# A change to a kernel

A Trainium2 kernel in raw Bass for eight cores. Each change is traced through the code before it is run; then its result is given, and at the end why.

## The inputs

From the reference program:

~~~python
D_MODEL = 1024
BATCH = 8
SEQ = 4096
DEPTH = 1
CHUNK = 64
N_LEFT_CHUNKS = 8
BAND = (N_LEFT_CHUNKS + 1) * CHUNK
D_MIX = D_MODEL
D_ATTN = D_MIX // 2
HEAD_DIM = 64
N_HEADS = D_ATTN // HEAD_DIM
D_POOL = D_MIX - D_ATTN
POOL_WINDOWS = (2, 4, 8, 16)
N_POOL_GROUPS = len(POOL_WINDOWS)
POOL_GROUP_DIM = D_POOL // N_POOL_GROUPS
REL_CLIP = 128
N_REL = 2 * REL_CLIP + 1
D_FF = 2816
D_IN = 3 * D_ATTN + D_POOL
EPS = 1e-6
NEG_INF = -1e30
def setup_inputs(seed: int = 0) -> dict:
    key = jax.random.key(seed)
    ks = jax.random.split(key, 20)
    f32 = jnp.float32
    L = DEPTH
    def nrm(k, shape, fan_in):
        return jax.random.normal(k, shape, f32) * fan_in ** -0.5
    def gain(k, shape):
        return 1.0 + 0.1 * jax.random.normal(k, shape, f32)
    return {
        "x": jax.random.normal(ks[0], (BATCH, SEQ, D_MODEL), f32),
        "ffn1_norm": gain(ks[1], (L, D_MODEL)),
        "ffn1_w_gate": nrm(ks[2], (L, D_MODEL, D_FF), D_MODEL),
        "ffn1_w_up": nrm(ks[3], (L, D_MODEL, D_FF), D_MODEL),
        "ffn1_w_down": nrm(ks[4], (L, D_FF, D_MODEL), D_FF),
        "mix_norm": gain(ks[5], (L, D_MODEL)),
        "w_in": nrm(ks[6], (L, D_MODEL, D_IN), D_MODEL),
        "q_norm": gain(ks[7], (L, HEAD_DIM)),
        "k_norm": gain(ks[8], (L, HEAD_DIM)),
        "rel_bias": 0.5 * jax.random.normal(ks[9], (L, N_HEADS, N_REL), f32),
        "pool_w": nrm(ks[10], (L, N_POOL_GROUPS, POOL_GROUP_DIM, POOL_GROUP_DIM), POOL_GROUP_DIM),
        "pool_scale": gain(ks[11], (L, D_POOL)),
        "w_out": nrm(ks[12], (L, D_MIX, D_MODEL), D_MIX),
        "ffn2_norm": gain(ks[13], (L, D_MODEL)),
        "ffn2_w_gate": nrm(ks[14], (L, D_MODEL, D_FF), D_MODEL),
        "ffn2_w_up": nrm(ks[15], (L, D_MODEL, D_FF), D_MODEL),
        "ffn2_w_down": nrm(ks[16], (L, D_FF, D_MODEL), D_FF),
        "final_norm": gain(ks[17], (L, D_MODEL)),
    }
~~~

## The kernel

This version passes the check below. Parts that the changes do not touch are left out, as marked.

~~~python
import numpy as np
from contextlib import ExitStack
import concourse.bass as bass
import concourse.mybir as mybir
from concourse.bass_utils import run_bass_kernel_spmd
F32 = mybir.dt.float32
BF16 = mybir.dt.bfloat16
ALU = mybir.AluOpType
AF = mybir.ActivationFunctionType
AX = mybir.AxisListType
D = 1024
DFF = 2816
NFC = DFF // 128
NDC = D // 128
T = 512
NR = 5
EPS = 1e-6
POOL_W = (2, 4, 8, 16)
G1, GM, G2, GF, QG, KG, PSC = 0, 8, 16, 24, 32, 33, 34
GCOL = {"N1": G1, "NM": GM, "N2": G2, "NF": GF}
MASKED = -30000.0
N_REL = 257
COLS = {"g1": 4096, "d1": 2816, "in": 4096, "out": 4096, "g2": 4096, "d2": 2816}
HELD = 6
def stages(NT):
    out = [dict(kind="NX", norm=("N1", 0))]
    out.append(dict(kind="GU", f=1, t=0, fin=[], sq=[(("N1", 1), 10)]))
    out.append(dict(kind="D", f=1, t=0, norm=("N1", 1)))
    out.append(dict(kind="GU", f=1, t=1, fin=[(("NM", 0), 2)], sq=[]))
    out.append(dict(kind="P", t=0, norm=None))
    out.append(dict(kind="DA", f=1, t=1, a=0, norm=None, hold=True))
    out.append(dict(kind="W", t=0))
    out.append(dict(kind="DT", f=1, t=1, norm=("N2", 0)))
    for i in range(1, NT):
        more = i + 1 < NT
        fin, sq = [(("NM", i), 2)], [(("N1", i + 1), 10)] if more else []
        if i == 1:
            fin, sq = [(("NM", 1), 9)], [(("NM", 1), 0), (("N1", 2), 13)]
        out.append(dict(kind="GU", f=2, t=i - 1, fin=fin, sq=sq))
        out.append(dict(kind="P", t=i, norm=("N1", i + 1) if more else None))
        out.append(dict(kind="DA", f=2, t=i - 1, a=i, norm=("N1", i + 1) if more else None, hold=not more))
        if more:
            out.append(dict(kind="GU", f=1, t=i + 1, fin=[(("NF", i - 1), 2)], sq=[]))
            out.append(dict(kind="W", t=i))
            out.append(dict(kind="D", f=1, t=i + 1, norm=("N2", i)))
        else:
            out.append(dict(kind="W", t=i))
            out.append(dict(kind="DT", f=2, t=i - 1, norm=("N2", i)))
            out.append(dict(kind="GU", f=2, t=i, fin=[(("NF", i - 1), 9)], sq=[(("NF", i - 1), 0)]))
            out.append(dict(kind="D", f=2, t=i, norm=None))
    out.append(dict(kind="NX", norm=("NF", NT - 1)))
    return out
def build_program(S):
    NT = S // T
    nc = bass.Bass("TRN2", target_bir_lowering=False, dynamic_dma_scratch_size=8192)
    dt = nc.dram_tensor
    x_h = dt("x", [NT, 128, NDC * T], F32, kind="ExternalInput").ap()
# ... lines 58 to 71 left out
    y_h = dt("y", [NT, 128, NDC * T], F32, kind="ExternalOutput").ap()
    plan = stages(NT)
    norm_no, h_slot, h_reader = {}, {}, {}
    gu_no, d_no = {}, {}
    units, first_unit = [], {}
    n_gu = n_d = 0
    for s_, st_ in enumerate(plan):
        k = st_["kind"]
        first_unit[s_] = len(units)
# ... lines 81 to 83 left out
            gu_no[s_] = n_gu
            n_gu += 1
            units += [("g%d" % st_["f"], u) for u in range(11)]
            for nm, _ in st_["sq"]:
                norm_no[nm] = len(norm_no)
            h_reader[("N1" if st_["f"] == 1 else "N2", st_["t"])] = ("GU", gu_no[s_])
        if k in ("D", "DA"):
            d_no[s_] = n_d
            n_d += 1
            held = k == "DA" and st_["hold"]
            units += [("d%d" % st_["f"], u) for u in range(HELD if held else 8)]
            if not held:
                norm_no[("NM" if st_["f"] == 1 else "NF", st_["t"])] = len(norm_no)
# ... lines 97 to 105 left out
    h_before, last = {}, {}
    for nm in sorted((n for n in norm_no if n[0] != "NF"), key=norm_no.get):
        h_slot[nm] = len(h_slot) % 2
        h_before[nm] = last.get(h_slot[nm])
        last[h_slot[nm]] = nm
    landed = {n: 16 * (n // NR + 1) for n in range(len(units))}
    whole = [st_["norm"] for st_ in plan if st_["kind"] in ("NX", "DT")]
    def whole_before(q):
        return sum(norm_no[nm] < q for nm in whole)
    def a_units(i):
        return 16 if i == 0 else 20
    def a_base(i):
        return 0 if i == 0 else 16 + 20 * (i - 1)
    def a_unit(i, n):
        per = a_units(i) // 4
        return n // per, (4, 0, 1, 2, 3)[n % per]
    def pair_end(i, n):
        return n % (a_units(i) // 4) == a_units(i) // 4 - 1
    def steps(i):
        per = a_units(i) // 4
        parts = [(0, 1), (2, 3)] if per == 4 else [(0, 1), (2, 3), (4,)]
        units_ = [tuple(per * hp + u for u in part) for hp in range(4) for part in parts]
        sizes = {0: (18, 11), NT - 1: (14, 8, 7)}.get(i, (20, 12, 8))
        out = [(7, units_[0], ())]
        for k, weigh in enumerate(units_):
            out.append((sizes[k % len(parts)], units_[k + 1] if k + 1 < len(units_) else (), weigh))
        out.append(((HELD if i in (0, NT - 1) else 8) * NFC - sum(o[0] for o in out), (), ()))
        return out
    def chunks_done(i, k):
        g = [o[0] for o in steps(i)]
        return range(sum(g[:k]) // NFC, sum(g[:k + 1]) // NFC)
    with ExitStack() as es:
        E = es.enter_context
        sb = lambda name, shape, dtype: E(nc.sbuf_tensor(name, shape, dtype))
        wr = sb("wr", [128, NR, 4096], BF16)
        xt = sb("xt", [128, 3, NDC, T], F32)
        hT = sb("hT", [128, 2, NDC, T], BF16)
        hid = sb("hid", [128, NFC, T], BF16)
        kT = sb("kT", [128, 4, 2 * T], BF16)
        V = sb("V", [128, 8, 4, 3, 64], BF16)
        qn = sb("qn", [128, 4, T], BF16)
        tab = sb("tab", [128, 8, 320], F32)
        PT = sb("PT", [128, 4, 2, T], BF16)
# ... lines 149 to 154 left out
        nsq = sb("nsq", [128, 2, T], F32)
        nacc = sb("nacc", [128, 2, T], F32)
        split = sb("split", [128, 3, T], BF16)
        onesb = sb("onesb", [128, 128], BF16)
        rstd = sb("rstd", [128, 2, T], F32)
        sq = sb("sq", [128, 2, T], BF16)
        rr = sb("rr", [128, 2, T], F32)
        prm = sb("prm_s", [128, 48], F32)
        epsc = sb("epsc", [128, 2], F32)
        onesf = sb("onesf", [128, 128], F32)
        bdiag = sb("bdiag", [128, 128], BF16)
        poolw = sb("poolw_s", [128, 4, 128], BF16)
        invc = sb("invc_s", [128, 4, 16], F32)
        gd = sb("gd", [128, 8], F32)
        ps = E(nc.psum_tensor("ps", [128, 4096], F32))
        rows = xt[:, 2].rearrange("p c t -> p (c t)")[:, 0:136 + 8 * N_REL]
        sem = lambda name: E(nc.semaphore(name))
        s_prm, s_c, s_c16 = sem("prm"), sem("const"), sem("const16")
        s_w0 = sem("w0_first")
        s_w = [sem(f"w{s}") for s in range(NR)]
        s_x0 = [sem(f"x0_{c}") for c in range(4)]
        s_x = [sem(f"x{b}") for b in range(3)]
        s_y = [sem(f"y{b}") for b in range(3)]
        p_gate, p_up, p_down = sem("p_gate"), sem("p_up"), sem("p_down")
# ... lines 179 to 182 left out
        a_nsq, a_nln, a_rstd = sem("a_nsq"), sem("a_nln"), sem("a_rstd")
        v_set, v_guard = sem("v_set"), sem("v_guard")
        g_set = sem("g_set")
        v_hid, v_res, v_mres = sem("v_hid"), sem("v_res"), sem("v_mres")
        v_add, v_h, v_split = sem("v_add"), sem("v_h"), sem("v_split")
        v_tree, v_dT, v_qk, v_bias, v_o = sem("v_tree"), sem("v_dT"), sem("v_qk"), sem("v_bias"), sem("v_o")
        block = E(nc.Block())
        bank = lambda b: ps[:, b * 512:(b + 1) * 512]
        SETUP = 5
        TREE = (2, 3, 4, 5)
        def wslot(n, cols):
            return wr[:, n % NR, 0:cols]
        def w_sem(n):
            return s_w[n % NR]
        def freed(n):
            s_ = max(s for s in first_unit if first_unit[s] <= n and plan[s]["kind"] not in ("NX",))
            st_, k = plan[s_], n - first_unit[s_]
            if st_["kind"] == "GU":
                return p_up, 22 * gu_no[s_] + 2 * k + 2
            if st_["kind"] in ("D", "DA"):
                return p_down, 8 * d_no[s_] + k + 1
            if st_["kind"] == "DT":
                return p_down, 8 * d_no[s_] + HELD + k + 1
            if st_["kind"] == "P":
                return ((p_u, 4 * st_["t"] + 4), (p_qk, 8 * st_["t"] + 4), (p_qk, 8 * st_["t"] + 8),
                        (p_v, 4 * st_["t"] + 4))[k]
            return p_out, 8 * st_["t"] + 4 * k + 4
        def h_done(nm):
            kind, k = h_reader[nm]
            return (p_up, 22 * k + 22) if kind == "GU" else (p_v, 4 * k + 4)
        def tensor_program(e):
            def token_sums(nm):
                q = norm_no[nm]
                if q >= 1:
                    e.wait_ge(a_nln, q)
                if nm in whole:
                    e.wait_ge(v_add, 7 * q + 7)
                    e.matmul(bank(7), lhsT=onesf[:], rhs=nacc[:, q % 2, :], start=True, stop=True).then_inc(p_sum, 1)
                else:
                    for k in range(3):
                        e.wait_ge(v_split, 5 * (q - whole_before(q)) + (1, 3, 5)[k])
                        ins = e.matmul(bank(7), lhsT=onesb[:], rhs=split[:, k, :], start=(k == 0), stop=(k == 2))
                    ins.then_inc(p_sum, 1)
            def gate_up(s_, st_):
                g, n0 = gu_no[s_], first_unit[s_]
                nm = ("N1" if st_["f"] == 1 else "N2", st_["t"])
                h, q = hT[:, h_slot[nm]], norm_no[nm]
                before = plan[s_ - 1]["kind"]
                if before not in ("NX", "DT"):
                    e.wait_ge(v_h, 8 * q + 8)
                prev_d = [d for s, d in d_no.items() if s < s_]
                prev_a = [p["a"] for p in plan[:s_] if p["kind"] == "DA"]
                j0 = 0
                if before == "NX":
                    w = wslot(n0, 4096).rearrange("p (m c f) -> p m c f", m=2, c=NDC)
                    e.wait_ge(s_w0, 16)
                    for c in range(NDC):
                        if c == NDC // 2:
                            e.wait_ge(w_sem(n0), landed[n0])
                        e.wait_ge(v_h, 8 * q + c + 1)
                        for j in range(2):
                            ins = e.matmul(bank(j), lhsT=w[:, 0, c, j * 128:j * 128 + 128], rhs=h[:, c, :], start=(c == 0),
                                           stop=(c == NDC - 1))
                            if c == NDC - 1:
                                ins.then_inc(p_gate, 1)
                            ins = e.matmul(bank(2 + j), lhsT=w[:, 1, c, j * 128:j * 128 + 128], rhs=h[:, c, :],
                                           start=(c == 0), stop=(c == NDC - 1))
                            if c == NDC - 1:
                                ins.then_inc(p_up, 1)
                    j0 = 2
                for j in range(j0, NFC):
                    n = n0 + j // 2
                    w = wslot(n, 4096).rearrange("p (m c f) -> p m c f", m=2, c=NDC)
                    lo = (j % 2) * 128
                    if j >= 2:
                        e.wait_ge(a_silu, 22 * g + j - 1)
                    elif prev_d:
                        e.wait_ge(v_res, 8 * max(prev_d) + 7 + j)
                    if j % 2 == 0:
                        e.wait_ge(w_sem(n), landed[n])
                    for c in range(NDC):
                        if j == 0 and before == "DT":
                            e.wait_ge(v_h, 8 * q + c + 1)
                        ins = e.matmul(bank(j % 2), lhsT=w[:, 0, c, lo:lo + 128], rhs=h[:, c, :], start=(c == 0),
                                       stop=(c == NDC - 1))
                    ins.then_inc(p_gate, 1)
                    if j >= 2:
                        e.wait_ge(v_hid, 22 * g + j - 1)
                    elif prev_a:
                        e.wait_ge(v_o, 8 * max(prev_a) + 7 + j)
                    for c in range(NDC):
                        ins = e.matmul(bank(2 + j % 2), lhsT=w[:, 1, c, lo:lo + 128], rhs=h[:, c, :], start=(c == 0),
                                       stop=(c == NDC - 1))
                    ins.then_inc(p_up, 1)
                    for fin, j1 in st_["fin"]:
                        if j == j1:
                            token_sums(fin)
            def down_mm(s_, m):
                dc, fc = divmod(m, NFC)
                n = first_unit[s_] + (dc - HELD if plan[s_]["kind"] == "DT" else dc)
                w = wslot(n, 2816).rearrange("p (c f) -> p c f", f=128)
                if fc == 0:
                    e.wait_ge(w_sem(n), landed[n])
                    if dc >= 2:
                        e.wait_ge(v_res, 8 * d_no[s_] + dc - 1)
                if dc == 0:
                    g = max(gu_no[s] for s in gu_no if s < s_)
                    if fc == 0:
                        e.wait_ge(a_silu, 22 * g + 22)
                    e.wait_ge(v_hid, 22 * g + fc + 1)
                ins = e.matmul(bank(dc % 2), lhsT=w[:, fc, :], rhs=hid[:, fc, :], start=(fc == 0), stop=(fc == NFC - 1))
                if fc == NFC - 1:
                    ins.then_inc(p_down, 1)
            def down(s_, st_):
                for m in range(8 * NFC):
                    down_mm(s_, m)
                    if m == NFC + 10 and st_["norm"] is not None:
                        token_sums(st_["norm"])
            def down_held(s_, st_):
                for m in range(HELD * NFC, 8 * NFC):
                    down_mm(s_, m)
                    if m == HELD * NFC + 14:
                        token_sums(st_["norm"])
            def projections(s_, st_):
                i, n0 = st_["t"], first_unit[s_]
# ... lines 308 to 311 left out
                h = hT[:, h_slot[nm]]
                e.wait_ge(v_h, 8 * norm_no[nm] + 8)
                g = max(gu_no[s] for s in gu_no if s < s_)
                for fu in range(4):
                    n = n0
                    w = wslot(n, 4096).rearrange("p (k c f) -> p k c f", k=4, c=NDC)
                    if fu == 0:
                        e.wait_ge(w_sem(n), landed[n])
                    if fu >= 2:
                        e.wait_ge(a_u, 4 * i + fu - 1)
# ... lines 322 to 331 left out
                def head_sums(r):
                    if r >= 2:
                        e.wait_ge(a_ln, 8 * i + r - 1)
                    elif r == 1 and st_["norm"] is not None:
                        e.wait_ge(a_nln, norm_no[st_["norm"]] + 1)
                    e.wait_ge(a_sq, 8 * i + r + 1)
                    e.matmul(bank(6 + r % 2), lhsT=bdiag[:], rhs=sq[:, r % 2, :], start=True, stop=True).then_inc(p_ones, 1)
# ... lines 339 to 367 left out
            def pooled(i, g):
                if g >= 2:
                    e.wait_ge(a_pool, 4 * i + g - 1)
                else:
                    e.wait_ge(a_ln, 8 * i + 7 + g)
                e.wait_ge(v_dT, 4 * i + g + 1)
                e.matmul(bank(6 + g % 2), lhsT=poolw[:, g, :], rhs=apT[:, 4 + g, :], start=True, stop=True).then_inc(p_pool, 1)
            def score_blocks(i, b):
                own, prev = i % 2, (i + 1) % 2
                if b == 4:
                    return [(own, 0, 0, 512)]
                if b == 3:
                    return [(prev, 3, 0, 512)]
                out = [(own, b + 1, (b + 1) * 128, 512)]
                return out if i == 0 else [(prev, b, 0, (b + 1) * 128)] + out
# ... lines 383 to 426 left out
            def out_projection(s_, st_):
                i, n0 = st_["t"], first_unit[s_]
                e.wait_ge(v_o, 8 * i + 6)
                e.wait_ge(a_pool, 4 * i + 4)
                def out_mm(dc, fc, first, last):
                    w = wslot(n0 + dc // 4, 4096).rearrange("p (k c f) -> p k c f", k=4, c=8)
                    ins = e.matmul(bank(4 + dc % 3), lhsT=w[:, dc % 4, fc, :], rhs=apT[:, fc, :], start=first, stop=last)
                    if last:
                        ins.then_inc(p_out, 1)
                e.wait_ge(w_sem(n0), landed[n0])
                for dc in range(2):
                    for fc in (4, 5, 6, 7, 0, 1, 2):
                        out_mm(dc, fc, fc == 4, False)
                e.wait_ge(v_o, 8 * i + 8)
                for dc in range(2):
                    out_mm(dc, 3, False, True)
                for dc in range(2, NDC):
                    if dc == 4:
                        e.wait_ge(w_sem(n0 + 1), landed[n0 + 1])
                    if dc >= 3:
                        e.wait_ge(v_mres, 8 * i + dc - 2)
                    for fc in range(8):
                        out_mm(dc, fc, fc == 0, fc == 7)
            e.wait_ge(v_set, 3)
            for s_, st_ in enumerate(plan):
                if st_["kind"] == "NX":
                    token_sums(st_["norm"])
                elif st_["kind"] == "GU":
                    gate_up(s_, st_)
                elif st_["kind"] == "D":
                    down(s_, st_)
                elif st_["kind"] == "DT":
                    down_held(s_, st_)
                elif st_["kind"] == "P":
                    projections(s_, st_)
                elif st_["kind"] == "DA":
                    down_attention(s_, st_)
                else:
                    out_projection(s_, st_)
        def scalar_program(e):
            def square(nm, c):
                q, t = norm_no[nm], nm[1]
                if c == 0:
                    if q >= 2:
                        e.wait_ge(p_sum, q - 1)
                    dst = nacc[:, q % 2, :]
                else:
                    m = 7 * q + c - 1
                    if m >= 2:
                        e.wait_ge(v_add, m - 1)
                    dst = nsq[:, m % 2, :]
                e.activation(out=dst, in_=xt[:, t % 3, c, :], func=AF.Square).then_inc(a_nsq, 1)
            def root(nm):
                q = norm_no[nm]
                e.wait_ge(p_sum, q + 1)
                if q >= 2:
                    e.wait_ge(v_h, 8 * (q - 1))
                e.activation(out=rstd[:, q % 2, :], in_=bank(7), func=AF.Ln, scale=1.0 / D,
                             bias=epsc[:, 0:1]).then_inc(a_nln, 1)
                e.wait_ge(a_nln, q + 1)
                e.activation(out=rstd[:, q % 2, :], in_=rstd[:, q % 2, :], func=AF.Exp, scale=-0.5).then_inc(a_rstd, 1)
            def gate_up(s_, st_):
                g = gu_no[s_]
                for j in range(NFC):
                    e.wait_ge(p_gate, 22 * g + j + 1)
                    if 22 * g + j >= 2:
                        e.wait_ge(v_hid, 22 * g + j - 1)
                    e.activation(out=sg[:, j % 2, :], in_=bank(j % 2), func=AF.Silu).then_inc(a_silu, 1)
                    for nm, j1 in st_["fin"]:
                        if j == j1 + 2:
                            root(nm)
                    for nm, j1 in st_["sq"]:
                        if j == j1 and nm[0] == "N1":
                            e.wait_ge(s_x[nm[1] % 3], 16 * (nm[1] // 3 + (nm[1] % 3 != 0)))
                        if j1 <= j < j1 + NDC:
                            square(nm, j - j1)
            def down_held(s_, st_):
                root(st_["norm"])
            def square_chunk(s_, st_, dc):
                e.wait_ge(v_res, 8 * d_no[s_] + dc + 1)
                square(("NM" if st_["f"] == 1 else "NF", st_["t"]), dc)
            def down(s_, st_):
                if st_["f"] == 2:
                    e.activation(out=epsc[:, 1:2], in_=epsc[:, 0:1], func=AF.Ln)
                for dc in range(NDC):
                    square_chunk(s_, st_, dc)
                    if dc == 0 and st_["norm"] is not None:
                        root(st_["norm"])
            def projections(s_, st_):
                i = st_["t"]
                for fu in range(4):
                    e.wait_ge(p_u, 4 * i + fu + 1)
                    if 4 * i + fu >= 2:
                        e.wait_ge(v_dT, 4 * i + fu - 1)
                    e.activation(out=ub[:, fu % 2, 16:16 + T], in_=bank(4 + fu % 2), func=AF.Copy).then_inc(a_u, 1)
                    if fu == 0 and st_["norm"] is not None:
                        root(st_["norm"])
                def head_root(r):
                    n = 8 * i + r
                    e.wait_ge(p_ones, n + 1)
                    if r >= 2:
                        e.wait_ge(v_qk, n - 1)
                    elif i > 0:
                        e.wait_ge(v_o, 8 * i)
                    e.activation(out=rr[:, r % 2, :], in_=bank(6 + r % 2), func=AF.Ln, scale=1.0 / 64,
                                 bias=epsc[:, 0:1]).then_inc(a_ln, 1)
                    e.wait_ge(a_ln, n + 1)
                    e.activation(out=rr[:, r % 2, :], in_=rr[:, r % 2, :], func=AF.Exp, scale=-0.5).then_inc(a_rr, 1)
                def values(ts):
                    e.wait_ge(p_v, 4 * i + ts + 1)
                    e.activation(out=V[:, 4 * (i % 2) + ts, :, 0:3:2, :],
                                 in_=bank(4 + ts % 2).rearrange("p (a e d) -> p a e d", a=4, e=2),
                                 func=AF.Copy).then_inc(a_v, 1)
                def pooled(g):
                    e.wait_ge(p_pool, 4 * i + g + 1)
                    e.activation(out=apT[:, 4 + g, :], in_=bank(6 + g % 2), func=AF.Copy,
                                 scale=prm[:, PSC + g:PSC + g + 1]).then_inc(a_pool, 1)
                for fq in range(8):
                    e.wait_ge(p_qk, 8 * i + fq + 1)
                    if 8 * i + fq >= 2:
                        e.wait_ge(p_ones, 8 * i + fq - 1)
                    e.activation(out=sq[:, fq % 2, :], in_=bank(fq % 4), func=AF.Square).then_inc(a_sq, 1)
                    if fq >= 1:
                        head_root(fq - 1)
                values(0)
                head_root(7)
                for ts in range(1, 4):
                    values(ts)
                    pooled(ts - 1)
                pooled(3)
            def exp_scores(i, n):
                hp, b = a_unit(i, n)
                k = a_base(i) + n
                e.wait_ge(v_bias, k + 1)
                if k >= 4:
                    e.wait_ge(p_pv, k - 3)
                lo = (b + 1) * 128 if i == 0 and b < 3 else 0
                pair = ps[:, (4 + 2 * (n % 2)) * 512:(6 + 2 * (n % 2)) * 512].rearrange("p (e t) -> p e t", e=2)
                e.activation(out=PT[:, n % 4, :, lo:T], in_=pair[:, :, lo:T], func=AF.Exp, scale=0.125,
                             bias=gd[:, 7:8]).then_inc(a_exp, 1)
# ... lines 567 to 587 left out
            def out_projection(s_, st_):
                i = st_["t"]
                for dc in range(NDC):
                    e.wait_ge(v_mres, 8 * i + dc + 1)
                    square(("N2", i), dc)
            e.wait_ge(v_set, 1)
            for s_, st_ in enumerate(plan):
                if st_["kind"] == "NX":
                    if s_ == 0:
                        for c in range(NDC):
                            if c % 2 == 0:
                                e.wait_ge(s_x0[c // 2], 16)
                            square(("N1", 0), c)
                    root(st_["norm"])
                elif st_["kind"] == "GU":
                    gate_up(s_, st_)
                elif st_["kind"] == "D":
                    down(s_, st_)
                elif st_["kind"] == "DT":
                    down_held(s_, st_)
                elif st_["kind"] == "P":
                    if st_["t"] == 0:
                        e.wait_ge(s_prm, 16)
                        e.wait_ge(v_guard, 9)
                    projections(s_, st_)
# ... lines 613 to 616 left out
        def vector_program(e):
            def add_square(nm, c):
                if c == 0:
                    return
                q = norm_no[nm]
                m = 7 * q + c - 1
                e.wait_ge(a_nsq, 8 * q + c + 1)
                if c >= 2:
                    e.wait_ge(v_add, m)
                e.tensor_tensor(out=nacc[:, q % 2, :], in0=nacc[:, q % 2, :], in1=nsq[:, m % 2, :],
                                op=ALU.add).then_inc(v_add, 1)
                if c == NDC - 1 and nm not in whole:
                    parts(q)
# ... lines 630 to 640 left out
            def normed(nm, c):
                q, t = norm_no[nm], nm[1]
                col = GCOL[nm[0]] + c
                if c == 0:
                    e.wait_ge(a_rstd, q + 1)
                    if nm[0] != "NF" and h_before[nm] is not None:
                        done, val = h_done(h_before[nm])
                        e.wait_ge(done, val)
                src = xt[:, t % 3, c, :]
                dst = src if nm[0] == "NF" else hT[:, h_slot[nm], c, :]
                e.scalar_tensor_tensor(out=dst, in0=src, scalar=prm[:, col:col + 1], in1=rstd[:, q % 2, :], op0=ALU.mult,
                                       op1=ALU.mult).then_inc(v_h, 1)
            def gate_up(s_, st_):
                g = gu_no[s_]
                prev_d = [d for s, d in d_no.items() if s < s_]
                for j in range(NFC):
                    e.wait_ge(p_up, 22 * g + j + 1)
                    e.wait_ge(a_silu, 22 * g + j + 1)
                    if j == 0 and prev_d:
                        e.wait_ge(p_down, 8 * max(prev_d) + 8)
                    e.tensor_tensor(out=hid[:, j, :], in0=sg[:, j % 2, :], in1=bank(2 + j % 2), op=ALU.mult).then_inc(v_hid, 1)
                    for nm, j1 in st_["fin"]:
                        if j1 + 3 <= j < j1 + 7:
                            normed(nm, 2 * (j - j1 - 3))
                            normed(nm, 2 * (j - j1 - 3) + 1)
                    for nm, j1 in st_["sq"]:
                        if j1 <= j < j1 + NDC:
                            add_square(nm, j - j1)
                    if s_ == 3 and j >= 18:
                        table_part(j - 18)
            def table_part(k):
# ... lines 672 to 690 left out
                else:
# ... lines 692 to 700 left out
                    e.tensor_scalar(out=gd[:, 6:7], in0=gd[:, 5:6], scalar1=-1.0, scalar2=60.0, op0=ALU.mult,
                                    op1=ALU.add).then_inc(v_guard, 1)
                    e.wait_ge(v_guard, 8)
                    e.tensor_scalar(out=gd[:, 7:8], in0=gd[:, 6:7], scalar1=0.0, scalar2=None,
                                    op0=ALU.min).then_inc(v_guard, 1)
            def down_held(s_, st_):
                for c in range(NDC):
                    normed(st_["norm"], c)
                    if c == 3:
                        residual(s_, st_, HELD)
                residual(s_, st_, HELD + 1)
            def residual(s_, st_, dc):
                e.wait_ge(p_down, 8 * d_no[s_] + dc + 1)
                xs = xt[:, st_["t"] % 3, dc, :]
                e.scalar_tensor_tensor(out=xs, in0=bank(dc % 2), scalar=0.5, in1=xs, op0=ALU.mult,
                                       op1=ALU.add).then_inc(v_res, 1)
            def down(s_, st_):
                nm = ("NM" if st_["f"] == 1 else "NF", st_["t"])
                for dc in range(NDC):
                    residual(s_, st_, dc)
                    if st_["norm"] is not None and 2 <= dc < 6:
                        normed(st_["norm"], 2 * (dc - 2))
                        normed(st_["norm"], 2 * (dc - 2) + 1)
                    add_square(nm, dc)
            def window_means(i, g):
                W_ = 16 + T
                A, B = ptmp[:, 0, :], ptmp[:, 1, :]
                U = ub[:, g % 2, :]
                t0 = sum(TREE[k] + 2 for k in range(g)) + 22 * i + (2 * g if i == 0 else 8)
                if t0 > 0:
                    e.wait_ge(v_tree, t0)
                e.tensor_copy(out=U[:, 0:16], in_=tails[:, g, :]).then_inc(v_tree, 1)
                e.wait_ge(a_u, 4 * i + g + 1)
                e.wait_ge(v_tree, t0 + 1)
                e.tensor_copy(out=tails[:, g, :], in_=U[:, T:T + 16]).then_inc(v_tree, 1)
                e.tensor_tensor(out=A[:, 1:W_], in0=U[:, 1:W_], in1=U[:, 0:W_ - 1], op=ALU.add).then_inc(v_tree, 1)
                Sx = A
                t0 += 3
                if g >= 1:
                    e.wait_ge(v_tree, t0)
                    e.tensor_tensor(out=B[:, 3:W_], in0=A[:, 3:W_], in1=A[:, 1:W_ - 2], op=ALU.add).then_inc(v_tree, 1)
                    Sx = B
                if g >= 2:
                    e.wait_ge(v_tree, t0 + 1)
                    e.tensor_tensor(out=A[:, 7:W_], in0=B[:, 7:W_], in1=B[:, 3:W_ - 4], op=ALU.add).then_inc(v_tree, 1)
                    Sx = A
                if g >= 3:
                    e.wait_ge(v_tree, t0 + 2)
                    e.tensor_tensor(out=B[:, 15:W_], in0=A[:, 15:W_], in1=A[:, 7:W_ - 8], op=ALU.add).then_inc(v_tree, 1)
                    Sx = B
                t0 += g
                e.wait_ge(v_tree, t0)
                dst = apT[:, 4 + g, :]
                if i == 0:
                    e.tensor_tensor(out=ptmp2[:], in0=Sx[:, 16:32], in1=invc[:, g, :], op=ALU.mult).then_inc(v_tree, 1)
                    e.wait_ge(v_tree, t0 + 1)
                    e.tensor_tensor(out=dst[:, 0:16], in0=ptmp2[:], in1=U[:, 16:32], op=ALU.subtract).then_inc(v_tree, 1)
                    t0 += 2
                lo = 16 if i == 0 else 0
                e.scalar_tensor_tensor(out=dst[:, lo:T], in0=Sx[:, 16 + lo:W_], scalar=1.0 / POOL_W[g],
                                       in1=U[:, 16 + lo:W_], op0=ALU.mult, op1=ALU.subtract).then_inc(v_tree, 1)
                e.wait_ge(v_tree, t0 + 1)
                e.engine_nop().then_inc(v_dT, 1)
            def projections(s_, st_):
                i = st_["t"]
                for g in range(3):
                    window_means(i, g)
                for fq in range(8):
                    if fq == 4:
                        window_means(i, 3)
                    e.wait_ge(a_rr, 8 * i + fq + 1)
                    pb = bank(fq % 4)
                    dst = qn[:, fq, :] if fq < 4 else kT[:, fq - 4, (i % 2) * T:(i % 2) * T + T]
                    gain = prm[:, QG:QG + 1] if fq < 4 else prm[:, KG:KG + 1]
                    e.scalar_tensor_tensor(out=dst, in0=pb, scalar=gain, in1=rr[:, fq % 2, :], op0=ALU.mult,
                                           op1=ALU.mult).then_inc(v_qk, 1)
# ... lines 777 to 792 left out
            def heads_scaled(i, hp):
                e.wait_ge(a_den, 4 * i + hp + 1)
                e.tensor_tensor(out=apT[0:64, hp, :], in0=bank(2)[0:64, :], in1=rr[0:64, hp % 2, :],
                                op=ALU.mult).then_inc(v_o, 1)
                e.tensor_tensor(out=apT[64:128, hp, :], in0=bank(3)[64:128, :], in1=rr[64:128, hp % 2, :],
                                op=ALU.mult).then_inc(v_o, 1)
# ... lines 799 to 818 left out
            def out_projection(s_, st_):
                i = st_["t"]
                for dc in range(NDC):
                    e.wait_ge(p_out, 8 * i + dc + 1)
                    xs = xt[:, i % 3, dc, :]
                    e.tensor_tensor(out=xs, in0=bank(4 + dc % 3), in1=xs, op=ALU.add).then_inc(v_mres, 1)
                    if dc > 0:
                        add_square(("N2", i), dc - 1)
                add_square(("N2", i), NDC - 1)
            e.memset(epsc[:], EPS).then_inc(v_set, 1)
            e.memset(onesf[:], 1.0).then_inc(v_set, 1)
            e.memset(onesb[:], 1.0).then_inc(v_set, 1)
            e.memset(tails[:], 0.0).then_inc(v_set, 1)
            e.memset(gd[:], 0.0).then_inc(v_set, 1)
            e.wait_ge(s_prm, 16)
            for s_, st_ in enumerate(plan):
                if st_["kind"] == "NX":
                    if s_ == 0:
                        for c in range(1, NDC):
                            add_square(("N1", 0), c)
                    for c in range(NDC):
                        normed(st_["norm"], c)
                elif st_["kind"] == "GU":
                    gate_up(s_, st_)
                elif st_["kind"] == "D":
                    down(s_, st_)
                elif st_["kind"] == "DT":
                    down_held(s_, st_)
                elif st_["kind"] == "P":
                    projections(s_, st_)
                elif st_["kind"] == "DA":
                    down_attention(s_, st_)
                else:
                    out_projection(s_, st_)
        def gpsimd_program(e):
            for half, x_part, landing in ((0, 1, s_w0), (1, 3, s_w[0])):
                e.wait_ge(s_x0[x_part], 16)
                c0 = half * NDC // 2
                e.dma_start(out=wslot(0, 4096).rearrange("p (m c f) -> p m c f", m=2, c=NDC)[:, :, c0:c0 + NDC // 2],
                            in_=w_h["g1"][0].rearrange("p (m c f) -> p m c f", m=2, c=NDC)[:, :, c0:c0 + NDC // 2]
                            ).then_inc(landing, 16)
            for n, (kind, k) in enumerate(units):
                if n == 0:
                    continue
                if n >= NR:
                    done, val = freed(n - NR)
                    e.wait_ge(done, val)
                e.dma_start(out=wslot(n, COLS[kind]), in_=w_h[kind][k]).then_inc(s_w[n % NR], 16)
                if n == NR:
                    e.memset(V[:, :, :, 1, :], 1.0).then_inc(g_set, 1)
                    e.dma_start(out=bdiag[:], in_=cb_h[:, :]).then_inc(s_c16, 16)
                    e.dma_start(out=poolw[:].rearrange("p g d -> p (g d)"), in_=poolw_h[:, :]).then_inc(s_c16, 16)
        def sync_program(e):
            def load_x(t):
                if t >= 3:
                    e.wait_ge(s_y[t % 3], 16 * (t // 3))
                e.dma_start(out=xt[:, t % 3], in_=x_h[t].rearrange("p (c t) -> p c t", c=NDC)).then_inc(s_x[t % 3], 16)
            def store_y(t):
                e.wait_ge(v_h, 8 * norm_no[("NF", t)] + 8)
                e.dma_start(out=y_h[t].rearrange("p (c t) -> p c t", c=NDC), in_=xt[:, t % 3]).then_inc(s_y[t % 3], 16)
            e.dma_start(out=prm[:], in_=prm_h[:, :]).then_inc(s_prm, 16)
            for c in range(4):
                e.dma_start(out=xt[:, 0, 2 * c:2 * c + 2, :],
                            in_=x_h[0].rearrange("p (c t) -> p c t", c=NDC)[:, 2 * c:2 * c + 2, :]).then_inc(s_x0[c], 16)
            e.wait_ge(p_up, 2)
            load_x(1)
            for s_, st_ in enumerate(plan):
                if st_["kind"] == "GU" and st_["f"] == 1 and st_["t"] == 1:
                    e.wait_ge(p_up, 24)
                    e.dma_start(out=rows, in_=rows_h[:, :]).then_inc(s_c, 16)
                    e.dma_start(out=tab[:].rearrange("p h q -> p (h q)"), in_=bias_h[:, :]).then_inc(s_c, 16)
                    e.dma_start(out=invc[:].rearrange("p g t -> p (g t)"), in_=invc_h[:, :]).then_inc(s_c, 16)
                if st_["kind"] == "GU" and st_["f"] == 2 and st_["t"] == 0:
                    e.wait_ge(v_guard, 4)
                    e.wait_ge(p_out, 1)
                    load_x(2)
                if st_["kind"] == "W" and 0 < st_["t"] < NT - 1:
                    store_y(st_["t"] - 1)
                if st_["kind"] == "D" and st_["f"] == 1 and 2 <= st_["t"] < NT - 1:
                    e.wait_ge(p_down, 8 * d_no[s_] + 1)
                    load_x(st_["t"] + 1)
                if st_["kind"] == "D" and st_["t"] == NT - 1 and st_["f"] == 2:
                    store_y(NT - 2)
            t = NT - 1
            for c in range(0, NDC, 2):
                e.wait_ge(v_h, 8 * norm_no[("NF", t)] + c + 2)
                e.dma_start(out=y_h[t].rearrange("p (c t) -> p c t", c=NDC)[:, c:c + 2, :],
                            in_=xt[:, t % 3, c:c + 2, :]).then_inc(s_y[t % 3], 16)
            for b in range(3):
                e.wait_ge(s_y[b], 16 * ((NT - b + 2) // 3 + (3 if b == (NT - 1) % 3 else 0)))
        @block.sync
        def _(e):
            sync_program(e)
        @block.gpsimd
        def _(e):
            gpsimd_program(e)
        @block.scalar
        def _(e):
            scalar_program(e)
        @block.vector
        def _(e):
            vector_program(e)
        @block.tensor
        def _(e):
            tensor_program(e)
    return nc
def host_consts(q_norm, k_norm, rel_bias, pool_w, pool_scale, ffn1_norm, mix_norm, ffn2_norm, final_norm):
    f32 = np.float32
    prm = np.zeros((128, 48), f32)
    for col, g in ((G1, ffn1_norm), (GM, mix_norm), (G2, ffn2_norm), (GF, final_norm)):
        prm[:, col:col + 8] = np.asarray(g, f32).reshape(8, 128).T
    prm[:, QG] = np.tile(np.asarray(q_norm, f32), 2)
    prm[:, KG] = np.tile(np.asarray(k_norm, f32), 2)
# ... lines 932 to 950 left out
    return dict(prm=prm, cb=cb, invc=invc.reshape(128, 64), biasT=biasT, rows=rows, poolw=pw)
def gate_up_units(wg, wu):
    w = np.stack([np.asarray(wg, np.float32), np.asarray(wu, np.float32)])
    w = w.reshape(2, 8, 128, 11, 256).transpose(3, 2, 0, 1, 4)
    return np.ascontiguousarray(w).reshape(11, 128, 4096)
def down_units(wd):
    w = np.asarray(wd, np.float32).reshape(22, 128, 8, 128).transpose(2, 1, 0, 3)
    return np.ascontiguousarray(w).reshape(8, 128, 2816)
def in_units(w):
    w = np.asarray(w, np.float32)
    out = []
    for lo in (1536, 0, 512):
        out.append(w[:, lo:lo + 512].reshape(8, 128, 4, 128).transpose(1, 2, 0, 3).reshape(128, 4096))
    out.append(w[:, 1024:1536].reshape(8, 128, 512).transpose(1, 0, 2).reshape(128, 4096))
    return np.ascontiguousarray(np.stack(out))
def out_units(w):
    w = np.asarray(w, np.float32).reshape(8, 128, 2, 4, 128).transpose(2, 1, 3, 0, 4)
    return np.ascontiguousarray(w).reshape(2, 128, 4096)
_NC_CACHE = {}
def make_in_maps(inputs, S):
# ... lines 971 to 979 left out
    NT = S // T
# ... lines 981 to 983 left out
        maps.append(dict(x=np.ascontiguousarray(xb).reshape(NT, 128, 4096), **shared))
    return maps
def kernel(**inputs):
    inputs = {k: np.asarray(v) for k, v in inputs.items()}
    B, S, _ = inputs["x"].shape
    if S not in _NC_CACHE:
# ... lines 990 to 999 left out
~~~

## The check

Each version is built for the chip and then run in the instruction-level simulator with its race detector on. The run must end, and the outputs must be finite and agree with the reference within bounds. A version can fail by a data race, a semaphore race, a deadlock, NaN or inf, wrong values, a read of memory that it has not written, or a refusal by the build. The simulator fills memory that was never written with NaN and refuses most reads of bytes that still belong to an earlier tile.

## Change 1, to the kernel above

~~~diff
--- before.py
+++ after.py
@@ -24,7 +24,7 @@
 HELD = 6
 def stages(NT):
     out = [dict(kind="NX", norm=("N1", 0))]
-    out.append(dict(kind="GU", f=1, t=0, fin=[], sq=[(("N1", 1), 10)]))
+    out.append(dict(kind="GU", f=1, t=0, fin=[], sq=[(("N1", 1), 14)]))
     out.append(dict(kind="D", f=1, t=0, norm=("N1", 1)))
     out.append(dict(kind="GU", f=1, t=1, fin=[(("NM", 0), 2)], sq=[]))
     out.append(dict(kind="P", t=0, norm=None))
@@ -47,8 +47,7 @@
             out.append(dict(kind="W", t=i))
             out.append(dict(kind="DT", f=2, t=i - 1, norm=("N2", i)))
             out.append(dict(kind="GU", f=2, t=i, fin=[(("NF", i - 1), 9)], sq=[(("NF", i - 1), 0)]))
-            out.append(dict(kind="D", f=2, t=i, norm=None))
-    out.append(dict(kind="NX", norm=("NF", NT - 1)))
+            out.append(dict(kind="DL", f=2, t=i, norm=("NF", i)))
     return out
 def build_program(S):
     NT = S // T
@@ -87,7 +86,7 @@
             for nm, _ in st_["sq"]:
                 norm_no[nm] = len(norm_no)
             h_reader[("N1" if st_["f"] == 1 else "N2", st_["t"])] = ("GU", gu_no[s_])
-        if k in ("D", "DA"):
+        if k in ("D", "DA", "DL"):
             d_no[s_] = n_d
             n_d += 1
             held = k == "DA" and st_["hold"]
@@ -109,7 +108,7 @@
         h_before[nm] = last.get(h_slot[nm])
         last[h_slot[nm]] = nm
     landed = {n: 16 * (n // NR + 1) for n in range(len(units))}
-    whole = [st_["norm"] for st_ in plan if st_["kind"] in ("NX", "DT")]
+    whole = [st_["norm"] for st_ in plan if st_["kind"] in ("NX", "DT", "DL")]
     def whole_before(q):
         return sum(norm_no[nm] < q for nm in whole)
     def a_units(i):
@@ -162,6 +161,7 @@
         prm = sb("prm_s", [128, 48], F32)
         epsc = sb("epsc", [128, 2], F32)
         onesf = sb("onesf", [128, 128], F32)
+        warm = sb("warm", [128, T], BF16)
         bdiag = sb("bdiag", [128, 128], BF16)
         poolw = sb("poolw_s", [128, 4, 128], BF16)
         invc = sb("invc_s", [128, 4, 16], F32)
@@ -186,9 +186,12 @@
         v_hid, v_res, v_mres = sem("v_hid"), sem("v_res"), sem("v_mres")
         v_add, v_h, v_split = sem("v_add"), sem("v_h"), sem("v_split")
         v_tree, v_dT, v_qk, v_bias, v_o = sem("v_tree"), sem("v_dT"), sem("v_qk"), sem("v_bias"), sem("v_o")
+        p_tail, p_tsum, a_tsq, a_tln, a_trs = sem("p_tail"), sem("p_tsum"), sem("a_tsq"), sem("a_tln"), sem("a_trs")
+        v_tres, v_tadd, v_ty = sem("v_tres"), sem("v_tadd"), sem("v_ty")
         block = E(nc.Block())
         bank = lambda b: ps[:, b * 512:(b + 1) * 512]
-        SETUP = 5
+        SETUP = 6
+        HALF = (slice(0, T // 2), slice(T // 2, T))
         TREE = (2, 3, 4, 5)
         def wslot(n, cols):
             return wr[:, n % NR, 0:cols]
@@ -199,7 +202,7 @@
             st_, k = plan[s_], n - first_unit[s_]
             if st_["kind"] == "GU":
                 return p_up, 22 * gu_no[s_] + 2 * k + 2
-            if st_["kind"] in ("D", "DA"):
+            if st_["kind"] in ("D", "DA", "DL"):
                 return p_down, 8 * d_no[s_] + k + 1
             if st_["kind"] == "DT":
                 return p_down, 8 * d_no[s_] + HELD + k + 1
@@ -211,6 +214,9 @@
             kind, k = h_reader[nm]
             return (p_up, 22 * k + 22) if kind == "GU" else (p_v, 4 * k + 4)
         def tensor_program(e):
+            def warm_up(n):
+                for _ in range(n):
+                    e.matmul(bank(0), lhsT=onesb[:], rhs=warm[:], start=True, stop=True)
             def token_sums(nm):
                 q = norm_no[nm]
                 if q >= 1:
@@ -298,6 +304,27 @@
                     down_mm(s_, m)
                     if m == NFC + 10 and st_["norm"] is not None:
                         token_sums(st_["norm"])
+            def down_last(s_, st_):
+                q, d = norm_no[st_["norm"]], d_no[s_]
+                for m in range(7 * NFC):
+                    down_mm(s_, m)
+                n = first_unit[s_] + 7
+                w = wslot(n, 2816).rearrange("p (c f) -> p c f", f=128)
+                def half_sums(h):
+                    e.wait_ge(v_tadd, h + 1)
+                    e.wait_ge(a_nln, q)
+                    e.matmul(bank(7)[:, HALF[h]], lhsT=onesf[:], rhs=nacc[:, q % 2, HALF[h]], start=True,
+                             stop=True).then_inc(p_tsum, 1)
+                e.wait_ge(w_sem(n), landed[n])
+                e.wait_ge(v_res, 8 * d + 6)
+                for h in range(2):
+                    for fc in range(NFC):
+                        ins = e.matmul(bank(1)[:, HALF[h]], lhsT=w[:, fc, :], rhs=hid[:, fc, HALF[h]], start=(fc == 0),
+                                       stop=(fc == NFC - 1))
+                        if h == 1 and fc == NFC - 4:
+                            half_sums(0)
+                    ins.then_inc(p_tail, 1)
+                half_sums(1)
             def down_held(s_, st_):
                 for m in range(HELD * NFC, 8 * NFC):
                     down_mm(s_, m)
@@ -447,14 +474,19 @@
                         e.wait_ge(v_mres, 8 * i + dc - 2)
                     for fc in range(8):
                         out_mm(dc, fc, fc == 0, fc == 7)
-            e.wait_ge(v_set, 3)
+            e.wait_ge(v_set, 4)
+            e.wait_ge(s_x0[0], 16)
+            warm_up(26)
             for s_, st_ in enumerate(plan):
                 if st_["kind"] == "NX":
                     token_sums(st_["norm"])
+                    warm_up(10)
                 elif st_["kind"] == "GU":
                     gate_up(s_, st_)
                 elif st_["kind"] == "D":
                     down(s_, st_)
+                elif st_["kind"] == "DL":
+                    down_last(s_, st_)
                 elif st_["kind"] == "DT":
                     down_held(s_, st_)
                 elif st_["kind"] == "P":
@@ -506,12 +538,28 @@
                 e.wait_ge(v_res, 8 * d_no[s_] + dc + 1)
                 square(("NM" if st_["f"] == 1 else "NF", st_["t"]), dc)
             def down(s_, st_):
-                if st_["f"] == 2:
-                    e.activation(out=epsc[:, 1:2], in_=epsc[:, 0:1], func=AF.Ln)
                 for dc in range(NDC):
                     square_chunk(s_, st_, dc)
                     if dc == 0 and st_["norm"] is not None:
                         root(st_["norm"])
+            def down_last(s_, st_):
+                q, t = norm_no[st_["norm"]], st_["t"]
+                e.activation(out=epsc[:, 1:2], in_=epsc[:, 0:1], func=AF.Ln)
+                for dc in range(7):
+                    square_chunk(s_, st_, dc)
+                m = 7 * q + 6
+                e.wait_ge(v_add, m - 1)
+                for h in range(2):
+                    e.wait_ge(v_tres, h + 1)
+                    e.activation(out=nsq[:, m % 2, HALF[h]], in_=xt[:, t % 3, 7, HALF[h]], func=AF.Square).then_inc(a_tsq, 1)
+                e.wait_ge(v_h, 8 * (q - 1))
+                for h in range(2):
+                    e.wait_ge(p_tsum, h + 1)
+                    rs = rstd[:, q % 2, HALF[h]]
+                    e.activation(out=rs, in_=bank(7)[:, HALF[h]], func=AF.Ln, scale=1.0 / D,
+                                 bias=epsc[:, 0:1]).then_inc(a_tln, 1)
+                    e.wait_ge(a_tln, h + 1)
+                    e.activation(out=rs, in_=rs, func=AF.Exp, scale=-0.5).then_inc(a_trs, 1)
             def projections(s_, st_):
                 i = st_["t"]
                 for fu in range(4):
@@ -599,10 +647,13 @@
                                 e.wait_ge(s_x0[c // 2], 16)
                             square(("N1", 0), c)
                     root(st_["norm"])
+                    e.activation(out=epsc[:, 1:2], in_=epsc[:, 0:1], func=AF.Silu)
                 elif st_["kind"] == "GU":
                     gate_up(s_, st_)
                 elif st_["kind"] == "D":
                     down(s_, st_)
+                elif st_["kind"] == "DL":
+                    down_last(s_, st_)
                 elif st_["kind"] == "DT":
                     down_held(s_, st_)
                 elif st_["kind"] == "P":
@@ -722,6 +773,28 @@
                         normed(st_["norm"], 2 * (dc - 2))
                         normed(st_["norm"], 2 * (dc - 2) + 1)
                     add_square(nm, dc)
+            def down_last(s_, st_):
+                nm, t = st_["norm"], st_["t"]
+                q = norm_no[nm]
+                for dc in range(7):
+                    residual(s_, st_, dc)
+                    add_square(nm, dc)
+                m = 7 * q + 6
+                for h in range(2):
+                    e.wait_ge(p_tail, h + 1)
+                    xs = xt[:, t % 3, 7, HALF[h]]
+                    e.scalar_tensor_tensor(out=xs, in0=bank(1)[:, HALF[h]], scalar=0.5, in1=xs, op0=ALU.mult,
+                                           op1=ALU.add).then_inc(v_tres, 1)
+                    e.wait_ge(a_tsq, h + 1)
+                    e.wait_ge(v_add, m)
+                    e.tensor_tensor(out=nacc[:, q % 2, HALF[h]], in0=nacc[:, q % 2, HALF[h]], in1=nsq[:, m % 2, HALF[h]],
+                                    op=ALU.add).then_inc(v_tadd, 1)
+                for h in range(2):
+                    e.wait_ge(a_trs, h + 1)
+                    for c in range(NDC):
+                        xs = xt[:, t % 3, c, HALF[h]]
+                        e.scalar_tensor_tensor(out=xs, in0=xs, scalar=prm[:, GF + c:GF + c + 1], in1=rstd[:, q % 2, HALF[h]],
+                                               op0=ALU.mult, op1=ALU.mult).then_inc(v_ty, 1)
             def window_means(i, g):
                 W_ = 16 + T
                 A, B = ptmp[:, 0, :], ptmp[:, 1, :]
@@ -828,6 +901,7 @@
             e.memset(epsc[:], EPS).then_inc(v_set, 1)
             e.memset(onesf[:], 1.0).then_inc(v_set, 1)
             e.memset(onesb[:], 1.0).then_inc(v_set, 1)
+            e.memset(warm[:], 1.0).then_inc(v_set, 1)
             e.memset(tails[:], 0.0).then_inc(v_set, 1)
             e.memset(gd[:], 0.0).then_inc(v_set, 1)
             e.wait_ge(s_prm, 16)
@@ -842,6 +916,8 @@
                     gate_up(s_, st_)
                 elif st_["kind"] == "D":
                     down(s_, st_)
+                elif st_["kind"] == "DL":
+                    down_last(s_, st_)
                 elif st_["kind"] == "DT":
                     down_held(s_, st_)
                 elif st_["kind"] == "P":
@@ -851,7 +927,7 @@
                 else:
                     out_projection(s_, st_)
         def gpsimd_program(e):
-            for half, x_part, landing in ((0, 1, s_w0), (1, 3, s_w[0])):
+            for half, x_part, landing in ((0, 0, s_w0), (1, 1, s_w[0])):
                 e.wait_ge(s_x0[x_part], 16)
                 c0 = half * NDC // 2
                 e.dma_start(out=wslot(0, 4096).rearrange("p (m c f) -> p m c f", m=2, c=NDC)[:, :, c0:c0 + NDC // 2],
@@ -880,7 +956,7 @@
             for c in range(4):
                 e.dma_start(out=xt[:, 0, 2 * c:2 * c + 2, :],
                             in_=x_h[0].rearrange("p (c t) -> p c t", c=NDC)[:, 2 * c:2 * c + 2, :]).then_inc(s_x0[c], 16)
-            e.wait_ge(p_up, 2)
+            e.wait_ge(p_up, 8)
             load_x(1)
             for s_, st_ in enumerate(plan):
                 if st_["kind"] == "GU" and st_["f"] == 1 and st_["t"] == 1:
@@ -897,15 +973,16 @@
                 if st_["kind"] == "D" and st_["f"] == 1 and 2 <= st_["t"] < NT - 1:
                     e.wait_ge(p_down, 8 * d_no[s_] + 1)
                     load_x(st_["t"] + 1)
-                if st_["kind"] == "D" and st_["t"] == NT - 1 and st_["f"] == 2:
+                if st_["kind"] == "DL":
                     store_y(NT - 2)
             t = NT - 1
-            for c in range(0, NDC, 2):
-                e.wait_ge(v_h, 8 * norm_no[("NF", t)] + c + 2)
-                e.dma_start(out=y_h[t].rearrange("p (c t) -> p c t", c=NDC)[:, c:c + 2, :],
-                            in_=xt[:, t % 3, c:c + 2, :]).then_inc(s_y[t % 3], 16)
+            for h in range(2):
+                for c in range(0, NDC, 2):
+                    e.wait_ge(v_ty, 8 * h + c + 2)
+                    e.dma_start(out=y_h[t].rearrange("p (c t) -> p c t", c=NDC)[:, c:c + 2, HALF[h]],
+                                in_=xt[:, t % 3, c:c + 2, HALF[h]]).then_inc(s_y[t % 3], 16)
             for b in range(3):
-                e.wait_ge(s_y[b], 16 * ((NT - b + 2) // 3 + (3 if b == (NT - 1) % 3 else 0)))
+                e.wait_ge(s_y[b], 16 * ((NT - b + 2) // 3 + (7 if b == (NT - 1) % 3 else 0)))
         @block.sync
         def _(e):
             sync_program(e)
~~~

### Trace

1. The diff, in order.
 - `stages`: the squares of ("N1",1) move from j=10 to j=14. The last D and the final NX become one stage `DL`.
 - Bookkeeping: `d_no`, `whole` and `freed` admit "DL".
 - New buffer `warm` [128, 512] BF16. Eight new semaphores: p_tail, p_tsum, a_tsq, a_tln, a_trs, v_tres, v_tadd, v_ty. `SETUP` becomes 6, and `HALF` is columns 0–255 and 256–511.
 - Tensor: `warm_up` into bank 0, and `down_last` on banks 0, 1 and 7. The opening wait becomes v_set 4, plus s_x0[0].
 - Scalar: `down_last`, a Silu into `epsc[:, 1:2]` after the NX, and the Ln preload moved from `down`.
 - Vector: `down_last` and the memset of `warm`.
 - GpSimd: the first weight halves wait for x parts 0 and 1. Sync: `load_x(1)` waits for p_up 8, the last stores go by halves, and the last count is +7.

2. Squares at j=14. `j1 <= j < j1 + NDC` gives j=14..21, and NFC is 22, so all eight chunks run. Vector calls `parts(q)` at c=7 in j=21, before D's `token_sums`. `load_x(1)` waits for p_up 8, which j=7 supplies. No cycle forms, because the tensor stream needs only `x_h[0]`, all eight chunks of it, until then. Settled.

3. Numbering for DL. `held` is false, so eight "d2" units are added and ("NF", NT-1) gets its norm number there, as the old D did. Lines 81–83 and 97–105 are left out. Call the number q and the down number d. The norm before it, ("NF", NT-2), is numbered in the preceding GU, hence q-1. `whole` still holds ("NF", NT-1), formerly through NX. `p_down` rises by 7 only in DL; `freed` is asked at most for unit 7-5=2 of DL, value 8d+3, which arrives.

4. Space. Printed buffers before the change: wr 40960, xt 49152, hT 16384, hid 22528, kT 8192, V 12288, qn 4096, tab 10240, PT 8192, nsq and nacc 8192, split 3072, rstd 4096, sq 2048, rr 4096, and small ones 2536, giving 196072 bytes. sg, ub, tails, ptmp, ptmp2 and apT are declared in left-out lines, so the exact total cannot be formed. `warm` adds 1024. With apT at 8192 and all the others as F32 the sum would be about 218 KB, against 229376 - 8192 = 221184 with the declared scratch. No overflow is shown.

5. Warm-up. Who writes `warm` before the first read? The fourth memset on Vector; `e.wait_ge(v_set, 4)` covers it and onesb (third). The memsets now number six, equal to SETUP. Bank 0 then receives 26 matmuls, and 10 more after `token_sums`. No other engine reads bank 0 until p_gate of the first GU. The Trainium skill's PSUM page says MATMULs start and complete in program order, and the GU's `start=(c == 0)` overwrites. That closes it.

6. Silu into `epsc[:, 1:2]`. Scalar waits for v_set 1, which the memset of epsc raises. Column 0 stays EPS, and no printed line reads column 1. The later Ln to the same column comes after self-waits such as `e.wait_ge(a_nln, q + 1)`. Harmless.

7. First weight halves. s_w0 and s_w[0] keep their counts of 16, and only the starting point moves. c=4 waits for `landed[n0]` = 16. Fine.

8. Vector and Scalar counts in DL. m=7q+6.
 - Scalar waits v_add ≥ m-1, so the add m-2, the previous reader of `nsq[:, m % 2]`, is done.
 - Scalar squares half h after v_tres h+1. Vector adds after a_tsq h+1 and v_add m, the adds of c=1..6.
 - rstd[q%2] is last read by norm q-2, and `v_h, 8 * (q - 1)` covers that.
 - Exp waits a_tln h+1 after Ln. v_ty rises by 8 per half; the stores wait 2,4,6,8 and then 10..16.
 - For the last buffer, eight stores need one share inside (NT-b+2)//3 plus 7. Correct.
 - In-place scaling of chunk c follows a_trs, which follows p_tsum, v_tadd and a_tsq, so the squares have read those bytes.

9. Bank 1 in `down_last` of the tensor stream. Before h=0, `e.wait_ge(v_res, 8 * d + 6)` shows that the residual of dc=5, the last reader of bank 1, is done. h=0 issues 22 matmuls to columns 0–255, and the last raises p_tail to 1. Then h=1 starts at once, with no wait, and writes columns 256–511 of the same bank over all partitions.

 What does Vector do meanwhile? `e.wait_ge(p_tail, h + 1)` passes at 1, and `in0=bank(1)[:, HALF[h]]` reads columns 0–255 of bank 1. Does anything hold the tensor stream? The first wait inside h=1 is `half_sums(0)` after fc == 18, so 19 matmuls, fc=0..18, are free to run. That same wait on v_tadd 1 requires Vector's read to fall before fc=19. The read is therefore placed opposite those 19 writes, with nothing between them.

 The bytes differ, but the bank and all four quadrants are the same. The Trainium skill's PSUM page says a TensorE write and a VectorE access to one bank and quadrant together raise a collision, even at disjoint columns, and asks for guarding by bank and quadrant. This suspicion stays open: no line closes it.

10. `start=True` at h=1 clears the bits of the whole bank 1 but not its data. h=0 is already finished, so values are not altered by that. The finding is one of concurrency only.

11. Bank 7 shows the same shape. `half_sums(0)` raises p_tsum to 1, and Scalar's Ln reads `bank(7)[:, HALF[0]]`. `half_sums(1)` writes columns 256–511 after v_tadd 2 and a_nln q, neither of which waits for a_tln 1. The Ln of half 0 and that matmul are unordered. An overlap here is possible, depending on how soon the second v_tadd comes.

12. Deadlock check of the tail: p_tail 1 → v_tres 1 → a_tsq 1 → v_tadd 1 → fc=19..21 → p_tail 2 → v_tres 2 → a_tsq 2 → v_tadd 2 → p_tsum 2. Scalar's first wait for p_tsum comes after both squares. No cycle.

13. Weighing. Counts, numbering and values hold. The first fault met is bank 1: Vector's residual of half 0 against TensorE's matmuls of half 1, unordered in every schedule. The bank 7 pair is second. The doubt left is whether the detector judges by bank or by bytes. The forecast is a data race reported as a PSUM bank conflict.

Verdict before the run: it fails with a data race (chance of passing: 27 in 100).

### Result

The version failed with a data race.

~~~text
PsumBankConflict: PSUM bank conflict (core 0): DVE READ(ps) and the earlier PE WRITE(ps) both use PSUM bank 1, partitions 0-31, and nothing orders them: the earlier instruction is PE instruction #11182 and engine DVE is only synchronized with PE instructions through #11163.
Prior Instruction I-21470 :  PE Matmult out=[dt.float32@ps_set+768:[[4096, 128], [1, 256]]] in=[dt.bfloat16@hid_set+9472:[[11264, 128], [1, 256]], dt.bfloat16@wr_set+6400:[[20480, 128], [1, 128]]] start_tensor_calc=False stop_tensor_calc=False tile_size=(128, 128) tile_position=(0, 0) 
Current Instruction I-7847 : DVE TensorScalarPtr out=[dt.float32@xt_set+7680:[[12288, 128], [1, 256]]] in=[dt.float32@ps_set+512:[[4096, 128], [1, 256]], 0.5, dt.float32@xt_set+7680:[[12288, 128], [1, 256]]] op0=AluOpType.mult reverse0=False op1=AluOpType.add reverse1=False apply_transpose=False is_tensor_scalar_addr=False is_scalar_tensor_tensor=True is_tensor_tensor_scan=False negate_second_output=False  update:S[v_tres]++1
~~~

## Trying a fix

Step 9 found it: DVE's `v_tres` residual reads `ps` from 512, half 0 of bank 1, while PE #11182, the fc=18 matmul of half 1, writes from 768; DVE is synchronized only through #11163. Step 11's bank 7 pair shares the slip. A repair must give each half its own bank in both pairs.

~~~diff
--- before.py
+++ after.py
@@ -314,5 +314,5 @@
                     e.wait_ge(v_tadd, h + 1)
                     e.wait_ge(a_nln, q)
-                    e.matmul(bank(7)[:, HALF[h]], lhsT=onesf[:], rhs=nacc[:, q % 2, HALF[h]], start=True,
+                    e.matmul(bank((7, 3)[h])[:, HALF[h]], lhsT=onesf[:], rhs=nacc[:, q % 2, HALF[h]], start=True,
                              stop=True).then_inc(p_tsum, 1)
                 e.wait_ge(w_sem(n), landed[n])
@@ -320,5 +320,5 @@
                 for h in range(2):
                     for fc in range(NFC):
-                        ins = e.matmul(bank(1)[:, HALF[h]], lhsT=w[:, fc, :], rhs=hid[:, fc, HALF[h]], start=(fc == 0),
+                        ins = e.matmul(bank(1 + h)[:, HALF[h]], lhsT=w[:, fc, :], rhs=hid[:, fc, HALF[h]], start=(fc == 0),
                                        stop=(fc == NFC - 1))
                         if h == 1 and fc == NFC - 4:
@@ -557,5 +557,5 @@
                     e.wait_ge(p_tsum, h + 1)
                     rs = rstd[:, q % 2, HALF[h]]
-                    e.activation(out=rs, in_=bank(7)[:, HALF[h]], func=AF.Ln, scale=1.0 / D,
+                    e.activation(out=rs, in_=bank((7, 3)[h])[:, HALF[h]], func=AF.Ln, scale=1.0 / D,
                                  bias=epsc[:, 0:1]).then_inc(a_tln, 1)
                     e.wait_ge(a_tln, h + 1)
@@ -784,5 +784,5 @@
                     e.wait_ge(p_tail, h + 1)
                     xs = xt[:, t % 3, 7, HALF[h]]
-                    e.scalar_tensor_tensor(out=xs, in0=bank(1)[:, HALF[h]], scalar=0.5, in1=xs, op0=ALU.mult,
+                    e.scalar_tensor_tensor(out=xs, in0=bank(1 + h)[:, HALF[h]], scalar=0.5, in1=xs, op0=ALU.mult,
                                            op1=ALU.add).then_inc(v_tres, 1)
                     e.wait_ge(a_tsq, h + 1)
~~~

Half 1 goes to bank 2 and its sums to bank 3. Both banks were last read by Vector in the last GU, and `down_mm` at dc=0 waits for all 22 counts of `v_hid`, so they are free. Readers move with the writers, and no count or space changes. The risk left is a later fault of the tail that the first stop hid; the recounted semaphores show none. Chance of passing: 88 in 100.

The patched version passed the check.

The run confirms the four hunks together; it was not made on a chip. The patch cures the bank 1 fault and keeps half 0's read beside half 1's matmuls. The bank 7 hunks were not tested alone. It gives up only banks 2 and 3, idle in this stage. "A repair must give each half its own bank" is too strong: waits on v_tres and a_tln before the second writes would also order them, at the cost of that overlap.

## Why change 1 failed

The deciding rule is on the Trainium skill's PSUM page: two engines that access one bank and quadrant at the same time collide, even at disjoint columns. Before the change, D put each whole chunk in one bank and waited for `v_res` before reusing it.

A chip would be harmed if the accesses overlap, which the layout invites: PSUM_COLLISION and, on that page's measurements, mostly wrong data for the reader. Not run on a chip.

The trace in hindsight. The forecast was right, and by the true cause. Step 9 decided it. The doubt in step 13, bank or bytes, is settled for the simulator: bank. Step 11's second pair, bank 7, was not reached by the failing run; the patched version moves the second sum to bank 3, so it lacks that fault.

Step 13's "unordered in every schedule" holds as a statement about ordering; it does not claim that the accesses must overlap in time. Step 3 rested on left-out lines, and step 4 partly guessed at buffers declared in left-out lines.

The deciding step 9 holds, and so does step 11.

To carry over. When a change lets one engine access part of a PSUM bank while another engine may access any part of it, disjoint columns are not enough. Check that the two parts lie in different banks or different 32-partition quadrants, or that a wait orders the two accesses.
